# Multi-layer hybrid network: convolution, recurrent, attention, mLSTM and feed-forward blocks

A Trainium2 kernel in Tile, and a series of changes to it. Each change is traced through the code, then its result is given.

The kernel runs four layers on the main sequence in block `b1`, then feed-forward, attention and mLSTM layers on main and context tiles in block `b2`. Activations are transposed on the TensorEngine and split (in `mod_xt` by `hilo`) into a high and a low part in the pair `xh`/`xl`; weights are loaded into `raw` and split into `ah`/`al` or `bh`/`bl` tiles, and `mm3` accumulates their products in the PSUM banks `mm` and `dn`. `down` evacuates the output projections into `self.res` through an `evac` callback, in `b2` that of `add_gated`, and `finish` interleaves the last projections with normalisation and with building the next pair. Semaphores, slot waits and issue order are generated from the tile accesses, and `pipeline` sets the order in which the stages of attention items are traced.

## The inputs

The reference program's inputs, by name, type and shape:

~~~text
x: float32 [1, 256, 1024]
positions: int32 [1, 256]
mix_norm: float32 [4, 1024]
conv_w_in: float32 [2, 1024, 3072]
conv_w: float32 [2, 3, 1024]
conv_w_out: float32 [2, 1024, 1024]
lru_w_in: float32 [1, 1024, 2560]
lru_conv_w: float32 [1, 4, 1280]
lru_conv_b: float32 [1, 1280]
lru_gate_a_w: float32 [1, 10, 128, 128]
lru_gate_a_b: float32 [1, 10, 128]
lru_gate_x_w: float32 [1, 10, 128, 128]
lru_gate_x_b: float32 [1, 10, 128]
lru_lambda: float32 [1, 1280]
lru_w_out: float32 [1, 1280, 1024]
mla_w_down: float32 [1, 1024, 704]
mla_q_norm: float32 [1, 384]
mla_kv_norm: float32 [1, 256]
mla_w_uq: float32 [1, 384, 1536]
mla_w_ukv: float32 [1, 256, 2048]
mla_qn_norm: float32 [1, 128]
mla_qr_norm: float32 [1, 64]
mla_kn_norm: float32 [1, 128]
mla_kr_norm: float32 [1, 64]
mla_w_o: float32 [1, 1024, 1024]
ffn_norm: float32 [4, 1024]
ffn_w_gu: float32 [4, 1024, 5632]
ffn_w_down: float32 [4, 2816, 1024]
c_2: float32 [1, 1024]
ctx_2: float32 [1, 256, 1024]
c_ctx_2: float32 [1024]
ada_w_2: float32 [2, 1024, 9216]
ada_b_2: float32 [2, 9216]
ln_g_2: float32 [2, 3, 1024]
ln_b_2: float32 [2, 3, 1024]
ffn_w_in_2: float32 [2, 2, 1024, 5632]
ffn_w_out_2: float32 [2, 2, 2816, 1024]
att_w_in_2: float32 [1, 1024, 1536]
att_q_gain_2: float32 [1, 128]
att_k_gain_2: float32 [1, 128]
att_w_out_2: float32 [1, 1024, 1024]
ml_w_in_2: float32 [1, 1024, 3088]
ml_gate_b_2: float32 [1, 16]
ml_conv_w_2: float32 [1, 3, 1024]
ml_conv_b_2: float32 [1, 1024]
ml_norm_g_2: float32 [1, 1024]
ml_w_out_2: float32 [1, 1024, 1024]
~~~

## The kernel

This version passes the check below. Parts that the changes do not touch are left out, as marked.

~~~python
import math
from contextlib import ExitStack, contextmanager
import numpy as np
import concourse.bass as bass
import concourse.tile as tile
from concourse import mybir
F32 = mybir.dt.float32
F32R = mybir.dt.float32r
BF16 = mybir.dt.bfloat16
I32 = mybir.dt.int32
AF = mybir.ActivationFunctionType
ALU = mybir.AluOpType
AX = mybir.AxisListType
P = 128
D = 1024
KD = 8
DFF = 2816
NCH = DFF // P
ALPHA = 4.0 ** 0.25
NEG = -1.0e30
POOL_LO = {"conv": 4, "ffn": 2, "lru": 2, "mla": 4, "att": 4, "mlstm": 4}
def host_constants():
# ... lines 23 to 40 left out
    c["k_invf"] = np.tile(inv[None, :], (P, 1)).astype(f)
    row = np.repeat(np.arange(4), 64).astype(f)
    col = np.tile(np.arange(64), 4).astype(f)
# ... lines 44 to 48 left out
    c["k_ax"] = np.stack([np.tile(cc, (1, 2)), np.tile(ss, (1, 2))], axis=1).astype(f)
    return c
class K:
    def __init__(self, ctx, tc, A, out, taps):
        self.ctx, self.tc, self.nc, self.A, self.out, self.taps = ctx, tc, tc.nc, A, out, taps
        self.cp = ctx.enter_context(tc.tile_pool(name="cp", bufs=1))
        self.wp = ctx.enter_context(tc.tile_pool(name="wp", bufs=1))
        self.ps = ctx.enter_context(tc.tile_pool(name="ps", bufs=1, space=bass.MemoryType.PSUM))
        dr = ctx.enter_context(tc.tile_pool(name="dr", bufs=1, space=bass.MemoryType.DRAM))
        self.mrow = [[dr.tile([72 * P], F32, name=f"mrow{l}{v}", tag=f"mrow{l}{v}") for v in range(2)] for l in range(2)]
# ... lines 59 to 68 left out
    def block(self, name):
        with self.tc.tile_pool(name=name, bufs=1) as p:
            self.blk = p
            yield
    @contextmanager
    def phase(self, name):
        with self.tc.tile_pool(name=name, bufs=1) as p:
# ... lines 76 to 79 left out
    def t(self, shape, tag, bufs=1, dt=F32):
        return self.ph.tile(shape, dt, name=tag, tag=tag, bufs=bufs)
    def b(self, shape, tag, bufs=1, dt=F32):
        return self.blk.tile(shape, dt, name=tag, tag=tag, bufs=bufs)
    def c(self, shape, tag, bufs=1, dt=F32):
        return self.cp.tile(shape, dt, name=tag, tag=tag, bufs=bufs)
    def mm_bank(self):
        return self.ps.tile([P, 512], F32, name="mm", tag="mm", bufs=4)
    def dn_bank(self):
        return self.ps.tile([P, 512], F32, name="dn", tag="dn", bufs=2)
    def any_bank(self):
        self.turn = (self.turn + 1) % 3
        return self.dn_bank() if self.turn == 0 else self.mm_bank()
    def tr_bank(self):
        return self.ps.tile([P, 512], F32, name="tr", tag="tr", bufs=2)
# ... lines 95 to 102 left out
    def hilo(self, hi, lo, src):
        self.nc.scalar.copy(hi, src)
        self.nc.vector.tensor_tensor(lo, src, hi.bitcast(F32), ALU.subtract)
    def pipeline(self, items, lag):
        depth = max(len(it) for it in items)
        for i in range(len(items) + lag * (depth - 1)):
            for s in range(depth):
                j = i - s * lag
                if 0 <= j < len(items) and s < len(items[j]):
                    items[j][s]()
# ... lines 113 to 119 left out
    def load_raw(self, views, parts=1):
        raw = self.wp.tile([P, 2048], F32, name="raw", tag="raw", bufs=3)
# ... lines 122 to 126 left out
    def split_w(self, src, kind, pool=None, bufs=4):
        a, b = src.shape[1], src.shape[2]
        pool = pool or self.wp
        th = pool.tile([P, 1024], F32R, name=kind + "h", tag=kind + "h", bufs=bufs)
        tl = pool.tile([P, 1024], F32R, name=kind + "l", tag=kind + "l", bufs=bufs)
# ... lines 132 to 143 left out
    def b_unit(self, w, c0, parts=1):
        raw = self.load_raw((w[:, c0 : c0 + 256].rearrange("(k p) c -> p k c", p=P), KD, 256), parts)
        return [lambda j=j: self.split_w(raw[:, :, j * P : (j + 1) * P], "b") for j in range(2)]
    def a_unit(self, w, c0):
        raw = self.load_raw((w[:, c0 : c0 + 256].rearrange("(k p) c -> p k c", p=P), KD, 256))
        ts = [self.split_w(raw[:, 4 * j : 4 * j + 4, :], "b") for j in range(2)]
        return lambda k: (ts[k // 4][0][:, k % 4, :], ts[k // 4][1][:, k % 4, :])
    def rows(self, w, r, n, c0=0, c1=D, kind="a"):
        raw = self.load_raw((w[r * P : (r + n) * P, c0:c1].rearrange("(r p) c -> p r c", p=P), n, c1 - c0))
        out = []
        for j in range(n):
            hi, lo = self.split_w(raw[:, j : j + 1, :], kind)
            out.append((hi[:, 0, :], lo[:, 0, :]))
        return out
    def consts(self):
# ... lines 159 to 165 left out
        nc.vector.memset(self.ones, 1.0)
        rows = []
        f = lambda a: a.rearrange("a (k p) -> (a k) p", p=P)
        ff = lambda a: a.rearrange("a b (k p) -> (a b k) p", p=P)
        rows += [("mix_norm", f(A["mix_norm"]), 32), ("conv_w", ff(A["conv_w"]), 48), ("pad0", None, 48)]
        rows += [("lru_conv_w", ff(A["lru_conv_w"]), 40), ("lru_conv_b", f(A["lru_conv_b"]), 10)]
        rows += [("lru_ba", A["lru_gate_a_b"][0], 10), ("lru_bx", A["lru_gate_x_b"][0], 10)]
        rows += [("lam", f(A["lru_lambda"]), 10), ("q_norm", f(A["mla_q_norm"]), 3), ("kv_norm", f(A["mla_kv_norm"]), 2)]
        rows += [("qn", A["mla_qn_norm"], 1), ("kn", A["mla_kn_norm"], 1)]
        rows += [("ml_conv_w", ff(A["ml_conv_w_2"]), 24), ("ml_conv_b", f(A["ml_conv_b_2"]), 8), ("ml_norm_g", f(A["ml_norm_g_2"]), 8)]
        rows += [("ffn_norm", f(A["ffn_norm"]), 32), ("pad1", None, 97)]
        rows += [("ada_b", f(A["ada_b_2"]), 144), ("ln_g", ff(A["ln_g_2"]), 48), ("ln_b", ff(A["ln_b_2"]), 48)]
        rows += [("c", f(A["c_2"]), 8), ("c_ctx", A["c_ctx_2"].rearrange("(k p) -> k p", p=P), 8)]
        assert sum(n for _, _, n in rows) == 640
        self.vecs = self.c([P, 640], "vecs")
        self.vidx = {}
# ... lines 182 to 186 left out
        later = []
        for name, view, n in rows:
            self.vidx[name] = off
            a = 0
            while a < n:
                i, r = (off + a) // P, (off + a) % P
                m = min(n - a, P - r)
                if view is not None:
                    if i == 0:
                        nc.scalar.dma_start(st[i][r : r + m, :], view[a : a + m, :])
                    else:
                        later.append((st[i][r : r + m, :], view[a : a + m, :]))
                a += m
            off += n
        for t in range(2):
            nc.sync.dma_start(self.res[t], A["x"][0, t * P : (t + 1) * P, :])
        def finish(i):
            tr = self.tr_bank()
            nc.tensor.transpose(tr[:, 0:P], st[i], self.ident)
            nc.vector.tensor_copy(self.vecs[:, i * P : (i + 1) * P], tr[:, 0:P])
        finish(0)
        self.load_vecs = lambda: [nc.gpsimd.dma_start(a, b) for a, b in later]
        self.late = lambda: [finish(i) for i in (1, 2, 3, 4)]
    def vec(self, name, j=0, n=1):
        o = self.vidx[name] + j
        return self.vecs[:, o : o + n]
    def xt(self):
        if not self.x_t:
            self.x_t = self.c([P, KD, 512], "xh", dt=F32R), self.c([P, KD, 512], "xl", dt=F32R)
        return self.x_t
    def to_xt(self, src, gain):
        nc = self.nc
        xh, xl = self.xt()
        for k2 in range(KD // 2):
            tr = self.tr_bank().rearrange("p (a n) -> p a n", a=2)
            for kk in range(2):
                k = 2 * k2 + kk
                for t in range(2):
                    nc.tensor.transpose(tr[:, kk, t * P : (t + 1) * P], src[t][:, k * P : (k + 1) * P], self.ident)
            for kk in range(2):
                k = 2 * k2 + kk
                g = gain(k)
                hi = xh[:, k, 0:256]
                nc.scalar.activation(hi, tr[:, kk, :], AF.Copy, scale=g)
                nc.vector.scalar_tensor_tensor(xl[:, k, 0:256], tr[:, kk, :], g, hi.bitcast(F32), ALU.mult, ALU.subtract)
        return xh, xl
    def rms_stats(self, src):
        nc = self.nc
        ss = self.c([P, 2], "ss", bufs=2)
        for t in range(2):
            junk = self.b([P, D], "junk", dt=BF16)
            nc.scalar.activation(junk, src[t], AF.Square, accum_out=ss[:, t : t + 1])
        return self.rsqrt(ss, 2, 1.0 / D, 1e-6, "rms")
    def row_bc(self, rs):
        nc = self.nc
        tr = self.tr_bank()
        for t in range(2):
            nc.tensor.matmul(
                tr[:, t * P : (t + 1) * P], rs[:, t : t + 1].broadcast_to([P, P]), self.ident, start=True, stop=True
            )
        rbc = self.b([P, 256], "rbc", bufs=2)
        nc.vector.tensor_copy(rbc, tr[:, 0:256])
        return rbc
    def down(self, hid, wts, tiles, evac, bank=None):
        for t in tiles:
            for f in range(2):
                dn = (bank or self.dn_bank)()
                self.mm3(
                    dn,
                    [
                        (h[0][:, t * P : (t + 1) * P], h[1][:, t * P : (t + 1) * P],
                         w[0][:, f * 512 : (f + 1) * 512], w[1][:, f * 512 : (f + 1) * 512])
                        for h, w in zip(hid, wts)
                    ],
                )
                evac(t, f, dn)
    def down_last(self, hid, wts):
        tf = [(t, f) for t in range(2) for f in range(2)]
# ... lines 265 to 277 left out
    def hid_tiles(self, bufs=4):
        return self.t([P, 512], "hh", bufs=bufs, dt=F32R), self.t([P, 512], "hl", bufs=bufs, dt=F32R)
    def run_fill(self, n):
        for i in range(n):
            if self.fill:
# ... lines 283 to 285 left out
                go(raw)
    def proj_b(self, outs, blocks, xt, c0, c1):
        xh, xl = xt
        for k in range(KD):
# ... lines 290 to 457 left out
    def lru_layer(self, l):
        nc, A = self.nc, self.A
        w, wo = A["lru_w_in"][0], A["lru_w_out"][0]
        W = 1280
        tap = lambda i, f: self.vec("lru_conv_w", i * 10 + f)
        with self.phase("lru"):
# ... lines 464 to 470 left out
            rec = {}
            def gates(g):
                gw = self.t([P, 2, 2, P], "gw", bufs=2)
                for i, n in enumerate(("lru_gate_a_w", "lru_gate_x_w")):
# ... lines 475 to 595 left out
    def bc_row(self, dst, view, n):
        self.nc.sync.dma_start(dst, view.rearrange("(o n) -> o n", o=1).broadcast_to([P, n]))
    def mla_layer(self, l):
# ... lines 599 to 602 left out
        with self.phase("mla"):
# ... lines 604 to 613 left out
            def unit(c0, a):
                wk = self.a_unit(wd, c0)
                for t in range(2):
                    bank = self.mm_bank()[:, 0:256]
                    ts = slice(t * P, (t + 1) * P)
                    self.mm3(bank, [(xh[:, k, ts], xl[:, k, ts], *wk(k)) for k in range(KD)])
                    nc.scalar.activation(cs[t][:, c0 + a : c0 + 256], bank[:, a:256], AF.Copy, scale=rs[:, t : t + 1])
# ... lines 621 to 646 left out
            V = [self.t([P, 8, P], f"V{t}") for t in range(2)]
            QR = self.t([P, 4, 256], "QR")
# ... lines 649 to 690 left out
            def q_item(q4, hp, t):
# ... lines 692 to 729 left out
                return [s0, s1]
            def attend(h):
                hp = slice((h % 2) * 64, (h % 2) * 64 + 64)
                st = {}
                def s0():
                    for t in range(2):
                        n = (t + 1) * P
                        ts = slice(t * P, (t + 1) * P)
                        s = self.mm_bank()[:, 0:n]
                        nc.tensor.matmul(s, QT[:, h, ts], KT[:, h, 0:n], start=True, stop=False)
                        nc.tensor.matmul(s, QR[hp, h // 2, ts], krt[hp, 0:n], start=False, stop=True)
                        p = self.t([P, 256], "p", bufs=6)
                        if t:
                            nc.scalar.copy(p[:, 0:P], s[:, 0:P])
                        nc.vector.tensor_tensor(p[:, t * P : n], s[:, t * P : n], mask, ALU.add)
                        nb = self.t([P, 1], "nb", bufs=4)
                        nc.vector.tensor_reduce(nb, p[:, 0:n], AX.X, ALU.max)
                        nc.vector.tensor_scalar(nb, nb, -sc, None, ALU.mult)
                        sm = self.t([P, 1], "sm", bufs=4)
                        nc.scalar.activation(p[:, 0:n], p[:, 0:n], AF.Exp, bias=nb, scale=sc, accum_out=sm)
                        nc.vector.reciprocal(sm, sm)
                        nc.vector.tensor_scalar(p[:, 0:n], p[:, 0:n], sm, None, ALU.mult)
                        st[t] = p
                def s1():
                    pt = self.t([P, 2, 256], "pt", bufs=2)
                    for t in range(2):
                        n = (t + 1) * P
                        tr = self.tr_bank()
                        for kt in range(t + 1):
                            nc.tensor.transpose(tr[:, kt * P : (kt + 1) * P], st[t][:, kt * P : (kt + 1) * P], self.ident)
                        nc.scalar.copy(pt[:, 0 : t + 1, t * P : (t + 1) * P], tr[:, 0:n].rearrange("p (a b) -> p a b", b=P))
                    st["pt"] = pt
                def s2():
                    pt = st["pt"]
                    o = self.dn_bank()[:, 0:256]
                    nc.tensor.matmul(o, V[0][:, h, :], pt[:, 0, :], start=True, stop=False)
                    nc.tensor.matmul(o[:, P:256], V[1][:, h, :], pt[:, 1, P:256], start=False, stop=True)
                    self.hilo(oh[:, h, :], ol[:, h, :], o)
                return [s0, s1, s2]
            def out_item(g):
                def s0():
                    wts = self.rows(wo, 2 * g, 2)
                    self.down([(oh[:, 2 * g + i, :], ol[:, 2 * g + i, :]) for i in range(2)], wts, (0, 1), self.add_res)
                return [s0]
            unit(448, 64)
            unit(256, 0)
            rkv = norms((1, 2))
            unit(0, 0)
            self.x_t = None
            kq = self.c([P, 2, KD, 256], "xh")
            oo = self.c([P, 2, KD, 256], "xl", dt=F32R)
            KT, QT, oh, ol = kq[:, 0], kq[:, 1], oo[:, 0], oo[:, 1]
            c_xt((3, 4))
            norms((0,))
            k_rope(rkv)
            q4t = [(q4, hp, t) for q4 in range(2) for hp in range(2) for t in range(2)]
            kv = [kv_item(*a) for a in q4t]
            qi = [q_item(*a) for a in q4t]
            at = [attend(h) for h in range(8)]
            first = kv[3][0]
            def third():
                first()
                c_xt((0, 1, 2))
            kv[3][0] = third
            items = kv[0:4] + qi[0:4]
            items += [kv[4], at[0], kv[5], kv[6], at[1], kv[7], qi[4], at[2], qi[5], qi[6], at[3], qi[7]]
            items += [at[4], out_item(0), at[5], out_item(1), at[6], at[7]]
            self.pipeline(items, 2)
            for g in (2, 3):
                out_item(g)[0]()
    def ada_prep(self):
        nc = self.nc
# ... lines 802 to 809 left out
    def ada_finish(self, l):
        nc = self.nc
        fold = self.fold.rearrange("p a b -> p (a b)")
        rows = self.c([P, 2, 512], "adaacc")
        for v in range(2):
            nk = 72 if (l == 0 or v == 0) else 40
            tr = self.tr_bank()
            nc.tensor.matmul(tr[:, 0 : 4 * nk], fold, self.modr[:, v, 0 : 4 * nk], start=True, stop=True)
            t4 = tr[:, 0 : 4 * nk].rearrange("p (k c) -> p c k", c=4)
            for c in range(4):
# ... lines 820 to 824 left out
            nc.tensor.transpose(tr[0:nk, 0:P], self.mod[l][:, v, 0:nk], self.ident)
            row = rows[:, v, 0:P]
            nc.vector.tensor_copy(row[0:nk], tr[0:nk, 0:P])
            nc.sync.dma_start(self.mrow[l][v][0 : nk * P].rearrange("(k p) -> k p", p=P), row[0:nk])
    def ada_unit(self, l, u):
# ... lines 830 to 833 left out
        def reduce(raw, acc):
            for v in range(both):
# ... lines 836 to 838 left out
                )
        def step(q):
            def load():
                raw = self.t([P, 2, 512], "adaraw", bufs=2)
# ... lines 843 to 864 left out
    def gate_bc(self, l, m, v):
        g = self.b([P, D], f"gate{v}")
        self.bc_row(g, self.mrow[l][v][m * D : (m + 1) * D], D)
        return g
    def ln_rows(self, l, i, factor):
        g = self.b([P, D], "lng")
        b = self.b([P, D], "lnb")
        self.bc_row(g, self.A["ln_g_2"][l, i], D)
        self.bc_row(b, self.A["ln_b_2"][l, i], D)
        if factor != 1.0:
            self.nc.scalar.mul(g, g, factor)
            self.nc.scalar.mul(b, b, factor)
        return g, b
    def ln_stats(self, t):
# ... lines 879 to 885 left out
        return mv, self.rsqrt(mv[:, 1:2], 1, 1.0, 1e-5, "lnr")
    def norm_tile(self, t):
        mv, r = self.ln_stats(t)
        nb = self.c([P, 1], "lnb", bufs=2)
        ins = self.nc.vector.tensor_scalar(nb, mv[:, 0:1], r, -1.0, ALU.mult, ALU.mult)
        self.nc.scalar.activation(self.res[t], self.res[t], AF.Identity, bias=nb, scale=r)
        return ins, self.last_pow
    def mod_vectors(self, l, ms, msh, v, ln=None):
        nc = self.nc
        a = self.c([P, 8], f"moda{v}", bufs=2)
# ... lines 896 to 905 left out
    def mod_xt(self, xt, v, a, b, src=None, pool=None):
        nc = self.nc
        xh, xl = xt
        src = src or self.res[2 * v : 2 * v + 2]
        cols = slice(v * 256, (v + 1) * 256)
        for k2 in range(KD // 2):
            tr = self.tr_bank().rearrange("p (a n) -> p a n", a=2)
            for kk in range(2):
                k = 2 * k2 + kk
                for t in range(2):
                    nc.tensor.transpose(
                        tr[:, kk, t * P : (t + 1) * P], src[t][:, k * P : (k + 1) * P], self.ident
                    )
            xm = (pool or self.blk).tile([P, 2, 256], F32, name="xm", tag="xm", bufs=2)
            for kk in range(2):
                k = 2 * k2 + kk
                if kk == 0:
                    nc.vector.tensor_scalar(xm[:, kk, :], tr[:, kk, :], a[:, k : k + 1], b[:, k : k + 1], ALU.mult, ALU.add)
                else:
                    nc.scalar.activation(xm[:, kk, :], tr[:, kk, :], AF.Identity, bias=b[:, k : k + 1], scale=a[:, k : k + 1])
            ks = slice(2 * k2, 2 * k2 + 2)
            self.hilo(xh[:, ks, cols], xl[:, ks, cols], xm)
    def residual(self, v, ln):
        nc = self.nc
        for t in (2 * v, 2 * v + 1):
            if ln is None:
                nc.scalar.mul(self.res[t], self.res[t], ALPHA)
            else:
                nc.gpsimd.tensor_tensor(self.res[t], self.res[t], ln[0], ALU.mult)
                nc.gpsimd.tensor_tensor(self.res[t], self.res[t], ln[1], ALU.add)
    @contextmanager
    def behind(self, chain):
        with ExitStack() as st:
            for i in chain:
                st.enter_context(self.tc.issue_after(i.ins))
            yield
    def add_gated(self, gates, fast=False):
        nc = self.nc
        def evac(t, f, dn):
            fs = slice(f * 512, (f + 1) * 512)
            tmp = self.t([P, 516], "gtmp", bufs=3)[:, 0:512]
            nc.vector.tensor_tensor(tmp, dn, gates[t // 2][:, fs], ALU.mult)
            e = nc.vector if fast else nc.gpsimd
            e.tensor_tensor(self.res[t][:, fs], self.res[t][:, fs], tmp, ALU.add)
        return evac
    def finish(self, downs, nv, l, ln, ms, msh, nres):
        xt = self.xt()
        for t in range(2):
            downs[t]()
            chain = self.norm_tile(t)
        a = [self.mod_vectors(l, ms, msh, v, ln) for v in range(nv)]
        self.mod_xt(xt, 0, *a[0])
        with self.behind(chain):
            for t in range(2, 2 * nv):
                downs[t]()
                self.norm_tile(t)
        rows = self.ln_rows(*ln, ALPHA)
        def late():
            if nv == 2:
                self.mod_xt(xt, 1, *a[1])
            self.residual(0, rows)
            if nres == 2:
                self.residual(1, rows)
        return xt, late
    def ffn2(self, l, i, mg, xt, late, order, after):
        nc, A = self.nc, self.A
        wi, wo = A["ffn_w_in_2"][l, i], A["ffn_w_out_2"][l, i]
        nv = len(order)
        N = 256 * nv
        tiles = tuple(range(2 * nv))
        def elementwise(ga, up, hh, hl):
            sl = self.t([P, 512], "sl", bufs=2)[:, 0:N]
            hd = self.t([P, 512], "hd", bufs=2)[:, 0:N]
            nc.scalar.activation(sl, ga[:, 0:N], AF.Silu)
            nc.vector.scalar_tensor_tensor(hd, sl, 0.5, up[:, 0:N], ALU.mult, ALU.mult)
            self.hilo(hh[:, 0:N], hl[:, 0:N], hd)
        pend = None
        with self.phase(f"ffn_{l}{i}"):
            for g in range(NCH // 2):
                c = 2 * g
                gu = self.b_unit(wi, c * P), self.b_unit(wi, DFF + c * P)
                hids, wts = [], None
                if g == 0:
                    ws = [gu[i][j]() for j in range(2) for i in range(2)]
                    banks = [self.mm_bank() for _ in range(4)]
                    for i_, v in enumerate(order):
                        vs = slice(v * 256, (v + 1) * 256)
                        self.proj_b([b[:, vs] for b in banks], ws, xt, v * 256, (v + 1) * 256)
                        if i_ == 0:
                            late()
                    for j in range(2):
                        hids.append(self.hid_tiles())
                        elementwise(banks[2 * j], banks[2 * j + 1], *hids[j])
                    wts = self.rows(wo, c, 2)
                    self.gates = [self.gate_bc(l, mg, v) for v in range(nv)]
                    evac, fast = self.add_gated(self.gates), self.add_gated(self.gates, True)
                else:
                    for j in range(2):
                        bank = [self.mm_bank() for _ in range(2)]
                        for i_ in range(2):
                            self.proj_b([bank[i_][:, 0:N]], [gu[i_][j]()], xt, 0, N)
                        hids.append(self.hid_tiles())
                        elementwise(*bank, *hids[j])
                        if j == 0:
                            if g < 10:
                                self.down(*pend, tiles, evac)
                            wts = self.rows(wo, c, 2)
                prev, pend = pend, (hids, wts)
                if g < 9:
                    self.stop_ahead = g == 8
                    self.run_fill(4)
                elif g == 9 and (l, i) == (0, 1):
                    self.ada_finish(1)
            def last(t):
                self.down(prev[0] + pend[0], prev[1] + pend[1], (t,), fast if t < 2 else evac, self.any_bank)
            return after([lambda t=t: last(t) for t in tiles])
    def att_layer(self, xt, late, after):
        nc, A = self.nc, self.A
        w, wo = A["att_w_in_2"][0], A["att_w_out_2"][0]
        i128 = 128.0**-0.5
        xh, xl = xt
        with self.phase("att"):
            ax = self.t([P, 2, 2, 256], "ax")
# ... lines 1029 to 1033 left out
            QT = self.t([P, 8, 512], "QT")
            KT = self.t([P, 2, 512], "KT")
            V = self.c([P, 2, 512], "adaacc").rearrange("p a (b n) -> p (a b) n", b=2)
            units = {}
            def proj_item(u, t, pre=None):
                ts = slice(t * P, (t + 1) * P)
                st = {}
                def s0():
                    if pre:
                        pre()
                    if u not in units:
                        units[u] = self.a_unit(w, u * 256)
                    bank = self.mm_bank()[:, 0:256]
                    self.mm3(bank, [(xh[:, k, ts], xl[:, k, ts], *units[u](k)) for k in range(KD)])
                    if u == 5:
                        nc.scalar.copy(V[:, t, :], bank)
# ... lines 1050 to 1079 left out
            pts = {}
            def attend(g, t, hh):
                k0 = 0 if t < 2 else 256
                n = 512 - k0
# ... lines 1084 to 1098 left out
                def s1():
                    if hh == 0:
                        pts[g, t] = [self.b([P, D], n_).rearrange("p (a n) -> p a n", a=2) for n_ in ("lng", "lnb")[: nk // 2]]
                    tr = self.tr_bank()
                    for kt in range(nk):
                        nc.tensor.transpose(tr[:, kt * P : (kt + 1) * P], st["p"][:, kt * P : (kt + 1) * P], self.ident)
                    for i in range(nk // 2):
                        src = tr[:, i * 256 : (i + 1) * 256].rearrange("p (a b) -> p a b", b=P)
                        dst = pts[g, t][i][:, :, hh * P : (hh + 1) * P]
                        if i:
                            nc.vector.tensor_copy(dst, src)
                        else:
                            nc.scalar.copy(dst, src)
                def s2():
                    if not ot:
                        ot.extend(self.xt())
                    oh, ol = ot
# ... lines 1116 to 1124 left out
                    )
                return [s0, s1, s2] if hh == 3 else [s0, s1]
            wts = {}
            def out_item(g, t):
                def s0():
                    if g not in wts:
                        wts[g] = self.rows(wo, 2 * g, 2)
                    oh, ol = ot
                    hids = [(oh[:, 2 * g + j, :], ol[:, 2 * g + j, :]) for j in range(2)]
                    self.down(hids, wts[g], (t,), self.add_gated(self.gates))
                return [s0]
            items = [proj_item(4, 0), proj_item(4, 1), proj_item(5, 0), proj_item(5, 1)]
            items += [proj_item(4, 2, late), proj_item(4, 3), proj_item(5, 2), proj_item(5, 3)]
            items += [proj_item(u, t) for u in range(4) for t in range(4)]
            self.pipeline(items, 2)
            self.gates = [self.gate_bc(0, 5, v) for v in range(2)]
            items = [attend(0, t, hh) for t in range(4) for hh in range(4)]
            def mixed(new, outs, first, step=1):
                its = []
                for i, it in enumerate(new):
                    its.append(it)
                    if i >= first and outs and (i - first) % step == 0:
                        its.append(outs.pop(0))
                return its + outs
            def last(t):
                for g in (2, 3):
                    if g not in wts:
                        wts[g] = self.rows(wo, 2 * g, 2)
                hids = [(ot[0][:, 4 + j, :], ot[1][:, 4 + j, :]) for j in range(4)]
                self.down(hids, wts[2] + wts[3], (t,), self.add_gated(self.gates, t < 2), self.any_bank)
            rest = [attend(1, t, hh) for t in (2, 3, 0, 1) for hh in range(4)]
            self.pipeline(items + mixed(rest, [out_item(g, t) for g in range(2) for t in range(4)], 10), 2)
            return after([lambda t=t: last(t) for t in range(4)])
    def mlstm_layer(self, xt, late, after):
        nc, A = self.nc, self.A
        w, wo = A["ml_w_in_2"][0], A["ml_w_out_2"][0]
        i128 = 128.0**-0.5
        xh, xl = xt
        ones, ident = self.ones, self.ident
        KO = (0, 2, 3, 1)
        with self.phase("mlstm"):
            tri = self.t([P, 5, P], "tri")
            nc.sync.dma_start(tri, A["k_tri"])
            J = tri[:, 4, :]
            mask = self.t([P, 2, P], "mask")
            nc.sync.dma_start(mask, A["k_mask"])
            graw = self.t([P, KD, 16], "graw")
            nc.sync.dma_start(graw, w[:, 3072:3088].rearrange("(k p) c -> p k c", p=P))
            gbias = self.t([16, 1], "gbias")
            nc.sync.dma_start(gbias, A["ml_gate_b_2"][0].rearrange("(p o) -> p o", o=1))
            QT = self.b([P, D], "gate1").rearrange("p (h n) -> p h n", h=4)
            kts = []
            qko = [None]
            def qk_block(f, blocks):
                ns = 1 if f < 4 else 2
                N = 256 * ns
# ... lines 1181 to 1188 left out
                o = qko[0][:, f % 2]
                tap = lambda i: self.vec("ml_conv_w", i * 8 + f)
                nc.vector.tensor_scalar(o[:, 0:ns], a[:, 0:ns, 1:257], tap(1), self.vec("ml_conv_b", f), ALU.mult, ALU.add)
                nc.vector.scalar_tensor_tensor(o[:, 0:ns], a[:, 0:ns, 0:256], tap(0), o[:, 0:ns], ALU.mult, ALU.add)
# ... lines 1193 to 1195 left out
                else:
                    if not kts:
                        kts.extend(self.b([P, D], n).rearrange("p (h n) -> p h n", h=2) for n in ("lng", "lnb"))
                    K = kts[(f - 4) // 2][:, f % 2, :].rearrange("p (t n) -> p t n", t=4)
# ... lines 1200 to 1210 left out
            G = self.t([P, 4, 2, 2, 4], "G")
            nf = self.t([P, 4, 2, 4], "nf")
            cum = self.t([P, 4, 2, 4], "cum")
            R = self.t([P, 4, 2, 4], "R")
# ... lines 1215 to 1244 left out
            MX = self.t([P, 2, 2, 4], "MX")
# ... lines 1246 to 1278 left out
            Y = [self.res[2 + t] for t in range(2)]
            Vs, Os, PM = {}, {}, {}
            def v_proj(h):
                V = self.t([P, 4, 256], "V", bufs=2)
                wk = self.a_unit(w, 1024 + h * 256)
                for t in range(4):
                    ts = slice(t * P, (t + 1) * P)
                    bank = self.mm_bank()[:, 0:256]
                    self.mm3(bank, [(xh[:, k, ts], xl[:, k, ts], *wk(k)) for k in range(KD)])
                    nc.scalar.copy(V[:, t, :], bank)
                Vs[h] = V
            def o_proj(h):
                O = self.t([P, 2, 256], "O", bufs=2)
                wk = self.a_unit(w, 2048 + h * 256)
                for t in range(2):
                    ts = slice(t * P, (t + 1) * P)
                    bank = self.mm_bank()[:, 0:256]
                    self.mm3(bank, [(xh[:, k, ts], xl[:, k, ts], *wk(k)) for k in range(KD)])
                    nc.scalar.activation(O[:, t, :], bank, AF.Tanh, scale=0.5)
                Os[h] = O
            def weights(h):
                rb = []
                for d in range(2):
                    bank = self.mm_bank()
                    for i, kt in enumerate(KO):
                        nc.tensor.matmul(
                            bank[:, i * P : (i + 1) * P], R[:, kt, d, h : h + 1].broadcast_to([P, P]), ident, start=True, stop=True
                        )
                    rb.append(bank)
                whs = self.c([P, 2, 512], "adaacc")
                for t in range(2):
                    s = self.dn_bank()
                    nc.tensor.matmul(s, QT[:, h, t * P : (t + 1) * P], kts[h // 2][:, h % 2, :], start=True, stop=True)
                    den = self.t([P, 2], "den", bufs=2)
                    dg = slice(0, P) if t == 0 else slice(384, 512)
                    df, dh = 1 - t, t
                    rest = slice(P, 512) if t == 0 else slice(0, 384)
                    half = slice(0, 384) if t == 0 else slice(P, 512)
                    sw = []
                    for d in (df, dh):
                        if d == df:
                            W, allc, cols = self.t([P, 512], "wf", bufs=2), slice(0, 512), rest
                        else:
                            W, allc, cols = whs[:, t, 0:384], half, slice(P, 384)
                        o = allc.start
                        at = lambda c: W[:, c.start - o : c.stop - o]
                        nc.vector.tensor_tensor(at(dg), rb[d][:, dg], mask[:, d, :], ALU.add)
                        b = nm[:, t, d, h : h + 1]
                        nc.scalar.activation(at(cols), rb[d][:, cols], AF.Exp, bias=b)
                        nc.scalar.activation(at(dg), at(dg), AF.Exp, bias=b)
                        nc.vector.scalar_tensor_tensor(
                            W, s[:, allc], i128, W, ALU.mult, ALU.mult, accum_out=den[:, d : d + 1]
                        )
                        sw.append(W)
                    nd = self.t([P, 2], "nd", bufs=2)
                    nc.vector.tensor_scalar(nd, den, -1.0, None, ALU.mult)
                    nc.vector.tensor_tensor(den, den, nd, ALU.max)
                    nc.vector.tensor_tensor(den, den, em[:, t, :, h], ALU.max)
                    nc.vector.reciprocal(den, den)
                    pm = sw[0]
                    nc.vector.tensor_scalar(pm, pm, den[:, df : df + 1], None, ALU.mult)
                    nc.vector.scalar_tensor_tensor(
                        pm[:, half], sw[1], den[:, dh : dh + 1], pm[:, half], ALU.mult, ALU.add
                    )
                    PM[h, t] = pm
            PT = {}
            def turn(h):
                for t in range(2):
                    tr = self.tr_bank()
                    for kt in range(4):
                        nc.tensor.transpose(tr[:, kt * P : (kt + 1) * P], PM[h, t][:, kt * P : (kt + 1) * P], ident)
                    pt = self.t([P, 516], "gtmp", bufs=3)[:, 0:512]
                    nc.scalar.copy(pt, tr)
                    PT[t] = pt
            def read(h):
                for t in range(2):
                    hb = self.mm_bank()[:, 0:256]
                    for i, kt in enumerate(KO):
                        nc.tensor.matmul(hb, PT[t][:, i * P : (i + 1) * P], Vs[h][:, kt, :], start=(i == 0), stop=(i == 3))
                    st = self.t([P, 6], "hst", bufs=2)
                    nc.vector.bn_stats(st, hb)
                    mv = self.t([P, 2], "hmv", bufs=2)
                    nc.vector.bn_aggr(mv, st)
                    r = self.rsqrt(mv[:, 1:2], 1, 4.0, 4e-5, "hlr")
                    y = Y[t][:, h * 256 : (h + 1) * 256]
                    nc.vector.tensor_scalar(y, hb, mv[:, 0:1], r, ALU.subtract, ALU.mult)
                    nc.vector.scalar_tensor_tensor(y, Os[h][:, t, :], 1.0, y, ALU.add, ALU.mult)
            hids = {}
            def y_xt(h):
                hh, hl = self.hid_tiles(2)
                tr = self.tr_bank().rearrange("p (a n) -> p a n", a=2)
                for kk in range(2):
                    k = 2 * h + kk
                    for t in range(2):
                        nc.tensor.transpose(tr[:, kk, t * P : (t + 1) * P], Y[t][:, k * P : (k + 1) * P], ident)
                for kk in range(2):
                    g = self.vec("ml_norm_g", 2 * h + kk)
                    ks = slice(kk * 256, (kk + 1) * 256)
                    nc.scalar.activation(hh[:, ks], tr[:, kk, :], AF.Copy, scale=g)
                    nc.vector.scalar_tensor_tensor(hl[:, ks], tr[:, kk, :], g, hh[:, ks].bitcast(F32), ALU.mult, ALU.subtract)
                hids[h] = [(hh[:, i * 256 : (i + 1) * 256], hl[:, i * 256 : (i + 1) * 256]) for i in range(2)]
            outw = {}
            def out(h, tiles):
                if h not in outw:
                    outw[h] = self.rows(wo, 2 * h, 2)
                self.down(hids[h], outw[h], tiles, self.add_gated(self.gates))
            units = {u: self.b_unit(w, u * 256) for u in (0, 1)}
            for f in range(4):
                qk_block(f, units[f // 2])
            late()
            gsb = gates_mm()
            units = {u: self.b_unit(w, u * 256) for u in (2, 3)}
            qk_block(4, units[2])
            gates_tm(gsb)
            qk_block(5, units[2])
            qk_block(6, units[3])
            cumsums()
            qk_block(7, units[3])
            rts = maxima_rows()
            v_proj(0)
            maxima_cols(rts)
            o_proj(0)
            self.gates = [self.gate_bc(1, 5, 0)]
            weights(0)
            v_proj(1)
            turn(0)
            weights(1)
            o_proj(1)
            read(0)
            v_proj(2)
            turn(1)
            weights(2)
            o_proj(2)
            y_xt(0)
            read(1)
            v_proj(3)
            turn(2)
            weights(3)
            o_proj(3)
            y_xt(1)
            read(2)
            out(0, (0, 1))
            turn(3)
            y_xt(2)
            read(3)
            out(1, (0, 1))
            y_xt(3)
            def last(t):
                for h in (2, 3):
                    if h not in outw:
                        outw[h] = self.rows(wo, 2 * h, 2)
                self.down(hids[2] + hids[3], outw[2] + outw[3], (t,), self.add_gated(self.gates, True), self.any_bank)
            return after([lambda t=t: last(t) for t in range(2)])
    def tap(self, name, tiles):
        if self.taps and name in self.taps:
            for i, t in enumerate(tiles):
                self.nc.sync.dma_start(self.taps[name][i * P : (i + 1) * P, :], self.res[t])
    def run(self):
        nc, A = self.nc, self.A
        first = []
        def ctx_xt():
            src = [self.t([P, D], f"ctx{t}") for t in range(2)]
            for t in range(2):
                nc.sync.dma_start(src[t], A["ctx_2"][0, t * P : (t + 1) * P, :])
            first.append(self.xt())
            self.mod_xt(first[0], 1, *self.mod_vectors(0, 1, 0, 1), src=src, pool=self.ph)
        with self.block("b1"):
            self.consts()
            for u in range(18):
                self.fill += self.ada_unit(0, u)
            for l in range(4):
                if l in (0, 3):
                    self.conv_layer(l, l // 3)
                elif l == 1:
                    self.lru_layer(l)
                else:
# ... lines 1455 to 1457 left out
                self.tap(f"ffn{l}", (0, 1))
        assert not self.fill
        xt = first[0]
        with self.block("b2"):
            self.res += [self.b([P, D], f"res{2 + t}") for t in range(2)]
            for t in range(2):
# ... lines 1464 to 1467 left out
            def late():
                self.mod_xt(xt, 0, *self.mod_vectors(0, 1, 0, 0))
                self.residual(0, None)
            xt, late = self.ffn2(0, 0, 2, xt, late, (1, 0), lambda d: self.finish(d, 2, 0, (0, 0), 4, 3, 2))
            xt, late = self.att_layer(xt, late, lambda d: self.finish(d, 2, 0, (0, 1), 7, 6, 2))
            xt, late = self.ffn2(0, 1, 8, xt, late, (0, 1), lambda d: self.finish(d, 2, 1, (0, 2), 1, 0, 2))
            assert not self.fill
            xt, late = self.ffn2(1, 0, 2, xt, late, (0, 1), lambda d: self.finish(d, 2, 1, (1, 0), 4, 3, 1))
            xt, late = self.mlstm_layer(xt, late, lambda d: self.finish(d, 1, 1, (1, 1), 7, 6, 1))
            self.ffn2(1, 1, 8, xt, late, (0,), self.last)
    def last(self, downs):
        nc = self.nc
        g, b = self.ln_rows(1, 2, 1.0)
        for t in range(2):
            downs[t]()
            z = self.res[t]
            mv, r = self.ln_stats(t)
            o = self.t([P, D], "out", bufs=2)
            for f in range(2):
                fs = slice(f * 512, (f + 1) * 512)
                nc.vector.scalar_tensor_tensor(o[:, fs], z[:, fs], mv[:, 0:1], g[:, fs], ALU.subtract, ALU.mult)
                nc.vector.scalar_tensor_tensor(o[:, fs], o[:, fs], r, b[:, fs], ALU.mult, ALU.add)
                nc.sync.dma_start(self.out[0, t * P : (t + 1) * P, fs], o[:, fs])
def build(tc, A, out, taps=None):
    with ExitStack() as ctx:
        K(ctx, tc, A, out, taps).run()
INS = [
# ... lines 1495 to 1501 left out
def kernel(**inputs):
# ... lines 1503 to 1508 left out
    for name, a in host.items():
        arrays[f"in_{name}"] = a
        A[name] = nc.dram_tensor(f"in_{name}", a.shape, mybir.dt.from_np(a.dtype), kind="ExternalInput").ap()
    out = nc.dram_tensor("out_0", (1, 256, D), F32, kind="ExternalOutput").ap()
# ... lines 1513 to 1517 left out
~~~

## The check

Each version is built for the chip and then run in the instruction-level simulator with its race detector on. The run must end, and the outputs must be finite and agree with the reference within bounds. A version can fail by a data race (a PSUM bank conflict among them), a semaphore race, a deadlock, NaN or inf, wrong values, a read of memory that it has not written, or a refusal by the build. The simulator fills memory that was never written with NaN and refuses most reads of bytes that still belong to an earlier tile. Tile gives a tile its slot at its first write; tiles of one tag take their slots in the order in which the code first writes them, while other ready work may be reordered; a deadlock over slots is found when the kernel is built.

## Change 1, to the kernel above

~~~diff
--- before.py
+++ after.py
@@ -1150,10 +1150,13 @@
                 for g in (2, 3):
                     if g not in wts:
                         wts[g] = self.rows(wo, 2 * g, 2)
+                if t == 2:
+                    rest = [attend(1, t_, hh) for t_ in (2, 3) for hh in range(4)]
+                    self.pipeline(mixed(rest, [out_item(g, t_) for g in range(2) for t_ in (2, 3)], 2), 2)
                 hids = [(ot[0][:, 4 + j, :], ot[1][:, 4 + j, :]) for j in range(4)]
                 self.down(hids, wts[2] + wts[3], (t,), self.add_gated(self.gates, t < 2), self.any_bank)
-            rest = [attend(1, t, hh) for t in (2, 3, 0, 1) for hh in range(4)]
-            self.pipeline(items + mixed(rest, [out_item(g, t) for g in range(2) for t in range(4)], 10), 2)
+            rest = [attend(1, t, hh) for t in range(2) for hh in range(4)]
+            self.pipeline(items + mixed(rest, [out_item(g, t) for g in range(2) for t in range(2)], 4), 2)
             return after([lambda t=t: last(t) for t in range(4)])
     def mlstm_layer(self, xt, late, after):
         nc, A = self.nc, self.A
@@ -1381,7 +1384,7 @@
             def out(h, tiles):
                 if h not in outw:
                     outw[h] = self.rows(wo, 2 * h, 2)
-                self.down(hids[h], outw[h], tiles, self.add_gated(self.gates))
+                self.down(hids[h], outw[h], tiles, self.add_gated(self.gates, h == 3))
             units = {u: self.b_unit(w, u * 256) for u in (0, 1)}
             for f in range(4):
                 qk_block(f, units[f // 2])
~~~

The change moves group-1 attention for tiles 2 and 3, with those tiles' `out_item` work, from the main pipeline of `att_layer` into `last(2)`. Two things are to be checked: whether columns 256:512 of `xh` and `xl` stay independent of the `mod_xt` that `finish` runs before `last(2)`, and whether the `ah`/`al` slots serve `wts[0]` to `wts[3]` in the new order of loads and reads.

`ot.extend(self.xt())` and the `xt = self.xt()` of `finish` return the same pair, the one kept in `self.x_t`. `self.mod_xt(xt, 0, *a[0])` writes columns 0:256. `last(2)`, `last(3)` and the moved `out_item` calls read `h[0][:, t * P : (t + 1) * P]` with t of 2 or 3, which lies in 256:512, and `finish` calls `mod_xt(xt, 1, ...)` only in `late`. The halves are disjoint, so this place holds.

`rows(wo, 2 * g, 2)` takes two `ah` and two `al` tiles, and each tag has four slots. `out_item(0, 0)` loads `wts[0]` and `out_item(1, 0)` loads `wts[1]`, which fills all four. Tiles 2 and 3 reuse both through `if g not in wts`, so these slots return only after matmuls inside `last(2)`.

`last(0)` is traced earlier and loads `wts[2]`, the fifth `ah` tile. `last(0)` and `last(1)` call `any_bank` four times, and every third call is a `dn` bank, so at least one `dn` tile needing `wts[2]` and `wts[3]` precedes the moved matmuls' `dn` banks. Those matmuls wait for that bank, the bank for `wts[2]`, and `wts[2]` for those matmuls.

Verdict: it deadlocks.

Result: the version deadlocked.

~~~text
DeadlockException: Deadlock detected!
Tile gate0_17624 (needed by I-17625, InstDMACopy from kernel.py::597) is waiting for a slot of tag 'gate0' (without tag= or offset=, a tile's tag is its name) of pool 'b2' (bufs=1); all of that tag's slots are held by gate0_16306.
Tile gate1_17626 (needed by I-17627, InstDMACopy from kernel.py::597) is waiting for a slot of tag 'gate1' (without tag= or offset=, a tile's tag is its name) of pool 'b2' (bufs=1); all of that tag's slots are held by gate1_16308.
Tile ah_16852 (needed by I-16854, InstTensorCopy from kernel.py::139) is waiting for a slot of tag 'ah' (without tag= or offset=, a tile's tag is its name) of pool 'wp' (bufs=4); all of that tag's slots are held by ah_16663, ah_16669, ah_16767, ah_16773.
[cut]
~~~

## Change 2, to the kernel above

~~~diff
--- before.py
+++ after.py
@@ -949,17 +949,16 @@
             e.tensor_tensor(self.res[t][:, fs], self.res[t][:, fs], tmp, ALU.add)
         return evac
     def finish(self, downs, nv, l, ln, ms, msh, nres):
+        rows = self.ln_rows(*ln, ALPHA)
         xt = self.xt()
         for t in range(2):
             downs[t]()
-            chain = self.norm_tile(t)
+            self.norm_tile(t)
         a = [self.mod_vectors(l, ms, msh, v, ln) for v in range(nv)]
         self.mod_xt(xt, 0, *a[0])
-        with self.behind(chain):
-            for t in range(2, 2 * nv):
-                downs[t]()
-                self.norm_tile(t)
-        rows = self.ln_rows(*ln, ALPHA)
+        for t in range(2, 2 * nv):
+            downs[t]()
+            self.norm_tile(t)
         def late():
             if nv == 2:
                 self.mod_xt(xt, 1, *a[1])
~~~

The change moves the `ln_rows` call in `finish` ahead of the down projections and drops the `behind(chain)` ordering around the later tiles. Two things are to be checked: whether every use of `lng` and `lnb` as `pts` or `kts` is traced before `ln_rows` first writes them, and whether the later `downs` and `norm_tile` calls are correct without the edges from `chain`.

`attend` fills `pts` in `s1`, and every `attend` item passes through a `self.pipeline(...)` call before `return after(...)` enters `finish`. `kts` is filled in `qk_block`, and `weights(0)` to `weights(3)`, which read it, also precede `after`. The rows of the preceding `finish` are read by `residual` inside `late`, which runs at `g == 0` in `ffn2`, in `proj_item(4, 2, late)`, or before `qk_block(4, units[2])`. Each earlier `lng` and `lnb` tile of the block therefore has its last use traced before `ln_rows`, and the single slot comes free. The `"lnb"` of `norm_tile` comes from `self.c`, another pool.

`issue_after` adds NoSync edges, which order issue on an engine and carry no data. The later `downs` read hidden chunks or columns 256:512 of `ot` and add into `res[2]` and `res[3]`; `mod_xt(xt, 0, ...)` reads `res[0]` and `res[1]` and writes 0:256. Each `norm_tile` depends on its own tile's adds through recorded accesses, and the two `nb` slots are reused only after the activation that reads them. With `nv` of 1 the second loop is empty.

Verdict: it passes the check.

Result: the version passed the check.

## Change 3, to the kernel above

~~~diff
--- before.py
+++ after.py
@@ -1381,7 +1381,7 @@
             def out(h, tiles):
                 if h not in outw:
                     outw[h] = self.rows(wo, 2 * h, 2)
-                self.down(hids[h], outw[h], tiles, self.add_gated(self.gates))
+                self.down(hids[h], outw[h], tiles, self.add_gated(self.gates, h == 3))
             units = {u: self.b_unit(w, u * 256) for u in (0, 1)}
             for f in range(4):
                 qk_block(f, units[f // 2])
@@ -1399,36 +1399,27 @@
             maxima_cols(rts)
             o_proj(0)
             self.gates = [self.gate_bc(1, 5, 0)]
-            weights(0)
-            v_proj(1)
-            turn(0)
-            weights(1)
-            o_proj(1)
-            read(0)
-            v_proj(2)
-            turn(1)
-            weights(2)
-            o_proj(2)
-            y_xt(0)
-            read(1)
-            v_proj(3)
-            turn(2)
-            weights(3)
-            o_proj(3)
-            y_xt(1)
-            read(2)
-            out(0, (0, 1))
-            turn(3)
-            y_xt(2)
-            read(3)
-            out(1, (0, 1))
-            y_xt(3)
-            def last(t):
-                for h in (2, 3):
-                    if h not in outw:
-                        outw[h] = self.rows(wo, 2 * h, 2)
-                self.down(hids[2] + hids[3], outw[2] + outw[3], (t,), self.add_gated(self.gates, True), self.any_bank)
-            return after([lambda t=t: last(t) for t in range(2)])
+            for h in range(4):
+                weights(h)
+                if h < 3:
+                    v_proj(h + 1)
+                else:
+                    out(1, (0, 1))
+                turn(h)
+                if h < 3:
+                    o_proj(h + 1)
+                if h == 3:
+                    y_xt(2)
+                read(h)
+                if h == 1:
+                    y_xt(0)
+                elif h == 2:
+                    out(0, (0, 1))
+                    y_xt(1)
+                elif h == 3:
+                    out(2, (0, 1))
+                    y_xt(3)
+            return after([lambda t=t: out(3, (t,)) for t in range(2)])
     def tap(self, name, tiles):
         if self.taps and name in self.taps:
             for i, t in enumerate(tiles):
~~~

The change rewrites the head sequence of `mlstm_layer` as a loop, projects heads 2 and 3 separately, and leaves only `out(3, (t,))` to `finish`. Two things are to be checked: whether each `y_xt` finds one of the two `hh`/`hl` slots whose `out` is already issued, and whether the three `gtmp` slots serve `turn`, `read` and `out` in the new order.

`hid_tiles(2)` gives `y_xt` two slots each of `hh` and `hl`. `y_xt(0)` and `y_xt(1)` take them at h of 1 and 2. `y_xt(2)` needs the first pair back, and its reader `out(0, (0, 1))` is traced at h of 2. `y_xt(3)` needs the second, read by `out(1, (0, 1))` right after `weights(3)`. Each `y_xt(k)` also follows `read(k)`, which writes its columns of `Y`. Heads 0 to 2 are projected once for both tiles and head 3 once per tile, so each contribution is added once; `h == 3` only moves the add to the VectorEngine.

`gtmp` has three slots. `turn(h)` takes two for `PT`, and `read(h)` releases both; between them stand only `o_proj` or `y_xt(2)`, which take none, and `PT` is not replaced before it is read. `out(0)` and `out(2)` follow `read(2)` and `read(3)`, and `out(1)` precedes `turn(3)`. Each `gtmp` tile of an `out` is released by its own add into `self.res`, which needs no later tile. At every request a slot is free or becoming free.

Verdict: it passes the check.

Result: the version passed the check.

## Change 4, on top of change 3

~~~diff
--- before.py
+++ after.py
@@ -775,7 +775,6 @@
             unit(256, 0)
             rkv = norms((1, 2))
             unit(0, 0)
-            self.x_t = None
             kq = self.c([P, 2, KD, 256], "xh")
             oo = self.c([P, 2, KD, 256], "xl", dt=F32R)
             KT, QT, oh, ol = kq[:, 0], kq[:, 1], oo[:, 0], oo[:, 1]
@@ -949,6 +948,7 @@
             e.tensor_tensor(self.res[t][:, fs], self.res[t][:, fs], tmp, ALU.add)
         return evac
     def finish(self, downs, nv, l, ln, ms, msh, nres):
+        rows = self.ln_rows(*ln, ALPHA)
         xt = self.xt()
         for t in range(2):
             downs[t]()
@@ -959,7 +959,6 @@
             for t in range(2, 2 * nv):
                 downs[t]()
                 self.norm_tile(t)
-        rows = self.ln_rows(*ln, ALPHA)
         def late():
             if nv == 2:
                 self.mod_xt(xt, 1, *a[1])
@@ -1139,21 +1138,19 @@
             self.pipeline(items, 2)
             self.gates = [self.gate_bc(0, 5, v) for v in range(2)]
             items = [attend(0, t, hh) for t in range(4) for hh in range(4)]
-            def mixed(new, outs, first, step=1):
-                its = []
-                for i, it in enumerate(new):
-                    its.append(it)
-                    if i >= first and outs and (i - first) % step == 0:
-                        its.append(outs.pop(0))
-                return its + outs
+            outs = [out_item(g, t) for g in range(2) for t in range(4)]
+            rest = [attend(1, t, hh) for t in range(4) for hh in range(4)]
+            for i, it in enumerate(rest):
+                items.append(it)
+                if i >= 6 and outs:
+                    items.append(outs.pop(0))
+            self.pipeline(items + outs, 2)
             def last(t):
                 for g in (2, 3):
                     if g not in wts:
                         wts[g] = self.rows(wo, 2 * g, 2)
                 hids = [(ot[0][:, 4 + j, :], ot[1][:, 4 + j, :]) for j in range(4)]
                 self.down(hids, wts[2] + wts[3], (t,), self.add_gated(self.gates, t < 2), self.any_bank)
-            rest = [attend(1, t, hh) for t in (2, 3, 0, 1) for hh in range(4)]
-            self.pipeline(items + mixed(rest, [out_item(g, t) for g in range(2) for t in range(4)], 10), 2)
             return after([lambda t=t: last(t) for t in range(4)])
     def mlstm_layer(self, xt, late, after):
         nc, A = self.nc, self.A
~~~

The change drops the `self.x_t` reset in `mla_layer`, moves `ln_rows` to the start of `finish`, and reorders second-group attention in `att_layer`. Two things are to be checked: whether `lng` and `lnb` are finished with as `pts` or `kts` before `ln_rows` writes them, and whether `xt()` returns tiles that own the `xh` and `xl` slots after `kq` and `oo` take them.

All sixteen group-1 `attend` items stand in `self.pipeline(items + outs, 2)`, ahead of `return after(...)`, so every `pts` tile is finished with in code order before `finish` starts. In the version it starts from, `kts` is read by `weights(h)` inside the loop, also before `after`. Earlier rows are consumed by `late`. `ln_rows` finds its slots, and this place holds.

`xh` and `xl` have one slot each in pool `cp`. `xt()` keeps its pair in `self.x_t`, and nothing clears it now. `kq` and `oo` are new tiles of those tags, while `first.append(self.xt())` returns the old pair. `late` in block `b2` writes that pair through `mod_xt(xt, 0, ...)`, and `ffn2` reads it. The old pair is therefore not released until after those accesses.

The first write into `kq` waits for that release. `KT` and `QT` are `kq`, so the scores in `attend` wait, and so do the transposes of its `s1` into `tr` banks. The `tr` banks of `late`'s `mod_xt` come later in the same tag and wait behind them. The old pair waits for that `mod_xt`, and `kq` waits for the old pair.

Verdict: it deadlocks.

Result: the version deadlocked.

~~~text
DeadlockException: Deadlock detected!
Tile xh_6213 (needed by I-6340, InstActivation from kernel.py::687) is waiting for a slot of tag 'xh' (without tag= or offset=, a tile's tag is its name) of pool 'cp' (bufs=1); all of that tag's slots are held by xh_99.
Tile tr_6439 (needed by I-6440, InstMatmult from kernel.py::686) is waiting for a slot of tag 'tr' (without tag= or offset=, a tile's tag is its name) of pool 'ps' (bufs=2); all of that tag's slots are held by tr_6337, tr_6376.
Tile raw_7270 (needed by I-7271, InstDMACopy from kernel.py::125) is waiting for a slot of tag 'raw' (without tag= or offset=, a tile's tag is its name) of pool 'wp' (bufs=3); all of that tag's slots are held by raw_6761, raw_7040, raw_7130.
[cut]
~~~

## Change 5, to the kernel above

~~~diff
--- before.py
+++ after.py
@@ -973,6 +973,7 @@
         nv = len(order)
         N = 256 * nv
         tiles = tuple(range(2 * nv))
+        held = 2 if nv == 2 else 1
         def elementwise(ga, up, hh, hl):
             sl = self.t([P, 512], "sl", bufs=2)[:, 0:N]
             hd = self.t([P, 512], "hd", bufs=2)[:, 0:N]
@@ -1007,8 +1008,7 @@
                         hids.append(self.hid_tiles())
                         elementwise(*bank, *hids[j])
                         if j == 0:
-                            if g < 10:
-                                self.down(*pend, tiles, evac)
+                            self.down(*pend, tiles[:held] if g == 10 else tiles, evac)
                             wts = self.rows(wo, c, 2)
                 prev, pend = pend, (hids, wts)
                 if g < 9:
~~~

The change makes `ffn2` run the pending down projection at `g == 10` for the first `held` tiles, where it ran none. Two things are to be checked: whether each hidden chunk is added to each tile of `self.res` exactly once across this call and `last`, and whether the `hh`/`hl` and `ah`/`al` slots still hold what `prev` and `pend` name when `last` reads them.

`NCH` is 22, so g runs 0 to 10, and each g makes two hidden chunks. At `j == 0` of step g, `pend` holds the chunks of g - 1. Steps 1 to 9 therefore add groups 0 to 8 to all `tiles`. At `g == 10` the changed line adds group 9 to `tiles[:held]`: tiles 0 and 1 when `nv` is 2, tile 0 when `nv` is 1. Afterwards `prev` is group 9 and `pend` is group 10, and `last(t)` still runs `self.down(prev[0] + pend[0], prev[1] + pend[1], (t,), ...)` for every t. Group 9, chunks 18 and 19, is thus added twice to the held tiles and once to the others. The three calls with `nv` of 2 double it in `res[0]` and `res[1]`, and the last call doubles it in `res[0]`.

`hid_tiles()` has four slots, and so has `ah`/`al`. Groups 9 and 10 take two each, and group 8 was released by the `down` at `g == 9`. The tiles that `prev` and `pend` name are intact, so no slot wait or stale read stops the kernel. It ends with finite but wrong sums in the output.

Verdict: it gives wrong values.

Result: the version gave wrong values.

~~~text
output 0 (1, 256, 1024): relative error 4.939e-02 (under 2e-2 is asked for); farthest at (0, 167, 1019): 0.3458488881587982 for -0.39360225200653076
~~~
